# A change to a kernel

A Trainium2 kernel in Tile for eight cores. Each change is traced through the code before it is run; then its result is given, and at the end why.

## The inputs

From the reference program:

~~~python
D_MODEL = 1024
BATCH = 1
SEQ = 512
DEPTH = 1
CHUNK = 64
D_MIX = D_MODEL
RET_WIDTH = D_MIX // 2
RET_HEADS = 4
RET_HEAD_DIM = RET_WIDTH // RET_HEADS
POOL_WIDTH = D_MIX - RET_WIDTH
POOL_WINDOWS = (2, 4, 8, 16)
POOL_GROUPS = len(POOL_WINDOWS)
POOL_GROUP_WIDTH = POOL_WIDTH // POOL_GROUPS
D_IN = 4 * RET_WIDTH + POOL_WIDTH
ROPE_BASE = 10000.0
N_EXPERTS = 32
TOP_K = 4
D_FF_EXPERT = D_MODEL
SWIGLU_LIMIT = 7.0
SWIGLU_ALPHA = 1.702
MOE_BLOCK = 128
EPS = 1e-6
kernel_name = "hybrid_retention_pool_moe_block"
_drawn_inputs = setup_float32
def setup_float32(seed: int = 0) -> dict:
    key = jax.random.key(0)
    ks = jax.random.split(key, 16)
    f32 = jnp.float32
    L, E, D, F = DEPTH, N_EXPERTS, D_MODEL, D_FF_EXPERT
    return {
        "x": jax.random.normal(ks[0], (BATCH, SEQ, D), f32),
        "norm_mix_w": 1.0 + 0.02 * jax.random.normal(ks[1], (L, D), f32),
        "w_in": jax.random.normal(ks[2], (L, D, D_IN), f32) * D ** -0.5,
        "ret_norm_w": 1.0 + 0.02 * jax.random.normal(ks[3], (L, RET_WIDTH), f32),
        "w_pool": jax.random.normal(ks[4], (L, POOL_GROUPS, POOL_GROUP_WIDTH, POOL_GROUP_WIDTH), f32) * POOL_GROUP_WIDTH ** -0.5,
        "pool_scale": 1.0 + 0.02 * jax.random.normal(ks[5], (L, POOL_WIDTH), f32),
        "w_out": jax.random.normal(ks[6], (L, D_MIX, D), f32) * D_MIX ** -0.5,
        "norm_ffn_w": 1.0 + 0.02 * jax.random.normal(ks[7], (L, D), f32),
        "w_router": jax.random.normal(ks[8], (L, D, E), f32) * D ** -0.5,
        "b_router": 0.01 * jax.random.normal(ks[9], (L, E), f32),
        "w_gu": jax.random.normal(ks[10], (L, E, D, 2 * F), f32) * D ** -0.5,
        "b_gu": 0.02 * jax.random.normal(ks[11], (L, E, 2 * F), f32),
        "w_down": jax.random.normal(ks[12], (L, E, F, D), f32) * F ** -0.5,
        "b_down": 0.02 * jax.random.normal(ks[13], (L, E, D), f32),
        "norm_final_w": 1.0 + 0.02 * jax.random.normal(ks[14], (D,), f32),
    }
def setup_float32(seed=0):
    import zlib
    import numpy as np
    out = dict(_drawn_inputs(seed))
    spreads = {}
    factors = {'ret_norm_w': 3.325, 'b_gu': 6.197, 'b_down': 7.044, 'norm_final_w': 2.87}
    for name, (base, spread) in spreads.items():
        noise = np.random.default_rng([zlib.crc32(name.encode()), seed]).standard_normal(out[name].shape)
        drawn = base * np.exp(spread * noise) if base else spread * noise
        out[name] = __import__('jax').numpy.asarray(drawn.astype(out[name].dtype))
    for name, factor in factors.items():
        out[name] = (out[name] * factor).astype(out[name].dtype)
    return out
def setup_inputs():
    return {k: jnp.asarray(v).astype(jnp.bfloat16) for k, v in setup_float32(0).items()}
~~~

## The kernel

This version passes the check below. Parts that the changes do not touch are left out, as marked.

~~~python
import numpy as np
import ml_dtypes
from concourse import bass, mybir
from concourse.libnrt import PhysicalAddress, get_dma_mask_from_physical, logical_to_physical_core_id
BF = mybir.dt.bfloat16
H16 = mybir.dt.float16
I32 = mybir.dt.int32
F32 = mybir.dt.float32
AF = mybir.ActivationFunctionType
OP = mybir.AluOpType
G8 = [list(range(8))]
EPS = 1e-6
CAP = 104
NWU, NWD, NW2 = 14, 8, 8
AHEAD = 3.1
HOLD = 12
def input_shard_spec():
    e8 = ("core_a", "core_b", "hbm")
    return {
        "w_gu": (None, e8, None, None),
        "b_gu": (None, e8, None),
        "w_down": (None, e8, None, None),
    }
def _tables():
    half = 64
# ... lines 26 to 63 left out
def kernel(tc, ins, outs):
# ... lines 65 to 72 left out
    V, S, P_, TE = nc.vector, nc.scalar, nc.gpsimd, nc.tensor
    def after(inst, prev, why):
        tc.add_manual_dep(inst.ins, prev.ins.name, mybir.DependencyInfo(mybir.DependencyClass.Sync, mybir.DependencyReason.DATA), reason=why)
    with tc.sbuf_pool(name="cst", bufs=1) as cp, \
            tc.sbuf_pool(name="wu", bufs=NWU) as wup, \
            tc.sbuf_pool(name="wd", bufs=NWD) as wdp:
        def T(shape, dt, name):
            return cp.tile(shape, dt, name=name)
# ... lines 81 to 89 left out
        def A(shape, dt, name):
            return ap.tile(shape, dt, name=name)
# ... lines 92 to 111 left out
        wfn = A([128, 512], BF, "wfn")
        wfl = T([128, 512], BF, "wfl")
        bdn = T([32, 1024], BF, "bdn")
        wo = A([128, 2, 1024], BF, "wo")
# ... lines 116 to 124 left out
        chain, held = [], []
        def paced(out, in_):
            i = D(out=out, in_=in_)
            if held:
                after(i, held.pop(), "the gates go first")
            ahead = 0.0
            for prev, us in chain[::-1]:
                ahead += us
                if ahead >= AHEAD:
                    after(i, prev, "load pacing")
                    break
            chain.append((i, max(0.2, np.prod(out.shape) * 2 / 330e3)))
        def load_win(b):
            D(out=win[b][:], in_=w_in[0, bass.ds(s * 512, 512), bass.ds(h * 128 + b * 512, 128)].rearrange("(j p) c -> p j c", p=128))
        def load_x(u):
            st = s if u == 0 else s1
            D(out=xa[:, 2 * u:2 * u + 2], in_=x[0, bass.ds(st * 256, 256), bass.ds(s * 512, 512)].rearrange("(a p) c -> p a c", p=128))
        load_x(0)
# ... lines 143 to 161 left out
        def late_small():
            paced(nrow[:, 0], ins["norm_ffn_w"][0:1, :])
            paced(nrow[:, 1], ins["norm_final_w"][:].rearrange("(o c) -> o c", o=1))
            paced(br[:], ins["b_router"][0:1, :])
            paced(bgr[:], ins["b_gu"][0].rearrange("e (b p) -> (e b) p", p=128))
        wu, wd = {}, {}
        seq = []
        for e in range(4):
            seq += [("u", e, g, gl) for g in range(4) for gl in range(2)]
            seq += [("q" if e == 3 else "d", e, g, 0) for g in range(4)]
        pools = {}
        def ring(kd, e, g, gl):
            i = g * 2 + gl
            return pools["late"] if (kd == "u" and ((e == 1 and i >= 6) or (e == 2 and i < NW2 - 2))) else wup
        def load(n):
            for _ in range(n):
                if not seq:
                    return
                kd, e, g, gl = seq.pop(0)
                if kd == "d":
                    t = wdp.tile([128, 2, 1024], BF, name="wd")
                    src = ins["w_down"][0, e, g * 256:g * 256 + 256, :].rearrange("(j p) c -> p j c", p=128)
                    wd[e, g] = t
                else:
                    t = ring(kd, e, g, gl).tile([128, 8, 256], BF, name="wu")
                    src = ins["w_gu"][0, e] if kd == "u" else ins["w_down"][0, e]
                    c0 = gl * 1024 + g * 256
                    src = src[:, c0:c0 + 256].rearrange("(j p) c -> p j c", p=128)
                    if kd == "u":
                        wu[e, g, gl] = t
                    else:
                        wd[e, g] = t
                nj = src.shape[1] // 2
# ... lines 195 to 210 left out
        NX = (776, 1152)
# ... lines 212 to 218 left out
        def route(src, dst, node):
            a, b = (logical_to_physical_core_id(k, node, trn_type="TRN2") for k in (src, dst))
            return get_dma_mask_from_physical(a, b), PhysicalAddress.from_phys(b)
        def swap(i):
            for arm in tc.SwitchCoreId([mybir.EngineType.Pool], n=256):
                me, node = arm.logical, arm.node_id_4
                eng, to = route(me, me ^ 1, node)
                cc.remote_dma(rcvt[i][:], sndt[i][:], remote_sem=sems[9 + i], pid=to.pnc, routing_id=to.rid, dma_engine_mask=eng)
                cc.wait_inc(sems[9 + i], bin(route(me ^ 1, me, node)[0]).count("1"), acquire=[rcvt[i][:]])
        def bcast(n, dst, src, **kw):
            return cc.remote_dma_broadcast_einops(dst, src, remote_sem=sems[n], **kw)
        cols = T([128, 4], F32, "cols")
        cols2 = T([128, 2], F32, "cols2")
        bgc = T([128, 64], F32, "bgc")
        x1h = T([128, 512], BF, "x1h")
        x1l = T([128, 512], BF, "x1l")
# ... lines 235 to 237 left out
        V.tensor_copy(out=identb[:], in_=ident)
# ... lines 239 to 242 left out
        banks = [pp.tile([128, 512], F32, name=f"bank{i}") for i in range(6)]
        if True:
# ... lines 245 to 247 left out
            def ps():
                turn[0] += 1
                return banks[turn[0] % 6]
            def tp(dt):
                return pt.tile([128, 512], F32, name="tp")[:].bitcast(dt)
            def heat(n, bank=4):
                for i in range(n):
                    TE.matmul(banks[bank][:], warm[:, 0:128], warm[:], start=True, stop=True)
# ... lines 256 to 269 left out
            rrow = A([128, 256], F32, "rrow")
            nwb = cols[:].unsqueeze(2).broadcast_to([128, 4, 128])
            msnd = snd[0][:, 768:776].bitcast(F32)
            mrcv = rcv[0][:, 768:776].bitcast(F32)
            tps = {}
            def square(t):
                S.activation(out=sqd[:, 0:512], in_=xa[:, t], func=AF.Square, accum_out=msnd[:, (t + 2) % 4:(t + 2) % 4 + 1])
            def turn_x(u):
                tps[u] = tp(BF)
                for a in range(2):
                    for j in range(4):
                        c0 = (a * 4 + j) * 128
                        TE.transpose(tps[u][:, c0:c0 + 128], xa[:, 2 * u + a, j * 128:j * 128 + 128], identb[:])
            def evac_x(u):
                for a in range(2):
                    c0 = u * 256 + a * 128
                    V.tensor_copy(out=xT[:, :, c0:c0 + 128], in_=tps[u][:, a * 512:a * 512 + 512].rearrange("p (j c) -> p j c", j=4))
            def fold(b, eng=P_):
                eng.tensor_tensor(out=wn[b][:, 0:2], in0=win[b][:, 0:2], in1=nwb[:, 0:2], op=OP.mult)
                V.tensor_tensor(out=wn[b][:, 2:4], in0=win[b][:, 2:4], in1=nwb[:, 2:4], op=OP.mult)
            def norm_rows():
                for i, dst in enumerate((wfn, wfl)):
                    acc = ps()
                    for hf in range(2):
                        TE.matmul(acc[hf * 64:hf * 64 + 64, :], ones[0:1, 0:64], nrow[:, i, hf * 512:hf * 512 + 512],
                                  start=True, stop=True, tile_position=(0, hf * 64))
                    S.copy(out=dst[:], in_=acc[:])
# ... lines 297 to 300 left out
            def proj_T(acc, b, c0, n):
                for j in range(4):
                    TE.matmul(acc[:, 0:n], wn[b][:, j, :], xT[:, j, c0:c0 + n], start=j == 0, stop=j == 3)
            def rope_apply(acc, c0, n, dst, nm, rope=rope):
                c = A([128, n], F32, nm + "c")
                r = A([128, n], F32, nm + "s")
                sl = slice(c0, c0 + n)
                V.tensor_tensor(out=c[:], in0=acc[:, sl], in1=rope[:, 0, sl], op=OP.mult)
                V.tensor_tensor(out=r[0:64], in0=acc[64:128, sl], in1=rope[64:128, 1, sl], op=OP.mult)
                V.tensor_tensor(out=r[64:128], in0=acc[0:64, sl], in1=rope[0:64, 1, sl], op=OP.mult)
                V.tensor_tensor(out=dst, in0=c[:], in1=r[:], op=OP.add)
            def natural(acc, b, tiles):
                for t in tiles:
                    for j in range(4):
                        TE.matmul(acc[:, t * 128:t * 128 + 128], xT[:, j, t * 128:t * 128 + 128], wn[b][:, j, :], start=t + j == 0, stop=j == 3, skip_group_check=True)
# ... lines 316 to 323 left out
            def score(m):
                acc = tp(F32)
                n0 = 128 if m == 1 else 0
                TE.matmul(acc[:, n0:256], kT[:, m * 128:m * 128 + 128], qT[:, n0:256], start=True, stop=True)
                V.scalar_tensor_tensor(out=sT[:, m, n0:256], in0=acc[:, n0:256], scalar=rstd[:, m:m + 1], in1=mask[m], op0=OP.mult, op1=OP.mult)
# ... lines 329 to 336 left out
            heat(2)
            def add(acc, c0, n, src):
                TE.matmul(acc[:, c0:c0 + n], identb[:], src, start=False, stop=True, skip_group_check=True)
            proj_T(lacc, 1, 256, 256)
# ... lines 341 to 347 left out
            S.copy(out=rope[64:128, 0], in_=rope[0:64, 0])
            V.tensor_scalar(out=rope[64:128, 1], in0=rope[0:64, 1], scalar1=-1.0, scalar2=None, op0=OP.mult)
            natural(vacc, 2, (0, 1, 2, 3))
            S.copy(out=snd[1][:, 0:256], in_=vacc[:, 256:512])
# ... lines 352 to 358 left out
            S.copy(out=snd[1][:, 1024:1152], in_=pacc[:, 128:256])
            add(kacc, 0, 256, rcv[0][:, 0:256])
            add(lacc, 0, 256, rcv[0][:, 256:512])
            add(qacc, 0, 256, rcv[0][:, 512:768])
            kosb = A([128, 256], F32, "kosb")
            S.copy(out=kosb[:], in_=lacc[:, 0:256])
            V.tensor_tensor(out=ms[:, 0:2], in0=msnd[:, 2:4], in1=mrcv[:, 0:2], op=OP.add)
            V.tensor_tensor(out=ms[:, 2:4], in0=msnd[:, 0:2], in1=mrcv[:, 2:4], op=OP.add)
            S.activation(out=lnm[:], in_=ms[:], func=AF.Ln, bias=epsc[:], scale=1.0 / 1024)
            S.activation(out=rstd[:], in_=lnm[:], func=AF.Exp, scale=-0.5)
            S.activation(out=mse[:], in_=lnm[:], func=AF.Exp)
            rope_apply(kacc, 0, 256, kT[:, 0:256], "k")
            for t in range(2):
                V.tensor_scalar(out=dg[:, t], in0=ident, scalar1=rstd[:, t:t + 1], scalar2=None, op0=OP.mult)
            rope_apply(qacc, 0, 256, qT[:], "q")
            V.tensor_tensor(out=rstd[:, 2:4], in0=rstd[:, 2:4], in1=tab[:, 896:898], op=OP.mult)
            swap(1)
            c_, r_ = A([128, 256], F32, "lc"), A([128, 256], F32, "ls")
            P_.tensor_tensor(out=c_[:], in0=kosb[:], in1=rope[:, 0, 256:512], op=OP.mult)
            P_.tensor_tensor(out=r_[0:64], in0=kosb[64:128], in1=rope[64:128, 1, 256:512], op=OP.mult)
            P_.tensor_tensor(out=r_[64:128], in0=kosb[0:64], in1=rope[0:64, 1, 256:512], op=OP.mult)
            P_.tensor_tensor(out=kT[:, 256:512], in0=c_[:], in1=r_[:], op=OP.add)
            for t in range(2):
                P_.tensor_scalar(out=dge[:, t], in0=identb[:], scalar1=mse[:, t:t + 1], scalar2=EPS, op0=OP.mult, op1=OP.mult)
# ... lines 383 to 387 left out
            score(1)
            add(vacc, 0, 512, rcv[1][:, 0:512])
            for t in range(4):
                S.activation(out=v[:, t], in_=vacc[:, t * 128:t * 128 + 128], func=AF.Copy, scale=rstd[:, t:t + 1])
            add(gacc, 0, 256, rcv[1][:, 512:768])
            add(pacc, 0, 256, rcv[1][:, 768:1024])
            add(pacc, 384, 128, rcv[1][:, 1024:1152])
            V.tensor_tensor(out=gw[:], in0=gacc[:, 0:256], in1=rrow[:], op=OP.mult)
            score(2)
            score(3)
            S.activation(out=sg[:], in_=gw[:], func=AF.Exp, scale=-1.0)
            for t in (0, 1, 3):
                S.activation(out=p[:, t], in_=pacc[:, t * 128:t * 128 + 128], func=AF.Copy, scale=rstd[:, t:t + 1])
            pc2 = tp(BF)
            TE.transpose(pc2[:, 0:2], small2[:], identb[0:2, 0:2])
            V.tensor_copy(out=cols2[:], in_=pc2[:, 0:2])
            oT = banks[0]
            for m in range(4):
                n0 = 128 if m == 1 else 0
                TE.matmul(oT[:, n0:256], v[:, m], sT[:, m, n0:256], start=m == 0, stop=m == 3, skip_group_check=True)
            pq = banks[1]
# ... lines 409 to 411 left out
            TE.matmul(pq[:, 128:256], p[:, 0], band[1], start=False, stop=True)
            S.activation(out=osq, in_=oT[:, 0:256], func=AF.Square)
            V.tensor_copy(out=pl, in_=pq[:, 0:256])
            V.tensor_scalar(out=sg[:], in0=sg[:], scalar1=1.0e18, scalar2=None, op0=OP.min)
            oms = banks[2]
            for t in range(2):
# ... lines 418 to 421 left out
            heat(2, 5)
            S.activation(out=orr[:], in_=oms[:, 0:256], func=AF.Ln)
            S.activation(out=sg[:], in_=sg[:], func=AF.Ln, bias=one1[:])
            V.scalar_tensor_tensor(out=orr[:], in0=orr[:], scalar=0.5, in1=sg[:], op0=OP.mult, op1=OP.add)
            S.activation(out=mine[:, 1], in_=pm[:, 0:256], func=AF.Copy, scale=cols2[:, 0:1])
            V.scalar_tensor_tensor(out=gw[:], in0=gw[:], scalar=cols2[:, 1:2], in1=oT[:, 0:256], op0=OP.mult, op1=OP.mult)
            S.activation(out=orr[:], in_=orr[:], func=AF.Exp, scale=-1.0)
            V.tensor_tensor(out=mine[:, 0], in0=gw[:], in1=orr[:], op=OP.mult)
            par = A([128, 2, 1024], H16, "par")
            accs = [banks[1], banks[3], banks[5], banks[4]]
            for kd in (1, 0):
                for a in range(2):
                    for hf in range(2):
                        acc = accs[a * 2 + hf]
                        TE.matmul(acc[:], mine[:, kd, a * 128:a * 128 + 128], wo[:, kd, hf * 512:hf * 512 + 512], start=kd == 1, stop=kd == 0)
                        if kd == 0 and hf == 0:
                            S.copy(out=par[:, a, 0:512], in_=acc[:])
                        elif kd == 0:
# ... lines 440 to 446 left out
            TE.transpose(bt[:, 0:64], bgr[:], identb[0:64, 0:64])
            bv = bgc[:].rearrange("p (e g k f) -> p e k g f", e=4, g=4, k=2)
            bs = bt[:, 0:64].rearrange("p (e k g f) -> p e k g f", e=4, k=2, g=4)
            for e in range(4):
                V.tensor_copy(out=bv[:, e, 0], in_=bs[:, e, 0])
                V.tensor_scalar(out=bv[:, e, 1], in0=bs[:, e, 1], scalar1=1.0, scalar2=None, op0=OP.add)
            x1 = A([128, 512], F32, "x1")
            x1p = ps()
            blocks = [(hf, sg_) for hf in range(2) for sg_ in range(2)]
            TE.matmul(x1p[:], identb[:], xo[:], start=True, stop=False, skip_group_check=True)
            for a in range(2):
                for b, (hf, sg_) in enumerate(blocks):
                    c0 = (sg_ * 2 + a) * 32
                    TE.matmul(x1p[b * 32:b * 32 + 32, :], con[:, 3, c0:c0 + 32], mrec[:, a, hf * 512:hf * 512 + 512],
                              start=False, stop=a == 1, tile_position=(0, b * 32), skip_group_check=True)
            sq = sqd[:, 0:512]
            ssq = A([128, 1], F32, "ssq")
            S.activation(out=sq, in_=x1p[:], func=AF.Square, accum_out=ssq[:])
            V.tensor_copy(out=x1[:], in_=x1p[:])
            mp = ps()
            TE.matmul(mp[:, 0:1], hsum[:], ssq[:], start=True, stop=True)
            r1 = A([128, 1], F32, "r1")
            S.activation(out=r1[:], in_=mp[:, 0:1], func=AF.Ln, bias=epsc[:])
            S.activation(out=r1[:], in_=r1[:], func=AF.Exp, scale=-0.5)
            h2 = A([128, 512], H16, "h2")
            V.scalar_tensor_tensor(out=h2[:], in0=x1[:], scalar=r1[:], in1=wfn[:], op0=OP.mult, op1=OP.mult)
# ... lines 473 to 485 left out
            top = A([64, 8], F32, "top")
            V.max(out=top[:], in_=lg[0:64, 0:32])
            nmx = A([64, 1], F32, "nmx")
            V.tensor_scalar(out=nmx[:], in0=top[:, 0:1], scalar1=-1.0, scalar2=None, op0=OP.mult)
            ex = A([64, 32], F32, "ex")
            last_exp = S.activation(out=ex[:], in_=lg[0:64, 0:32], func=AF.Exp, bias=nmx[:])
            after(S.preload_act_table_set("sigmoid_and_others"), last_exp, "table order")
            gm = A([64, 32], F32, "gm")
# ... lines 494 to 496 left out
            gates = A([64, 32], H16, "gates")
            gates_i = V.tensor_scalar(out=gates[:], in0=gm[:], scalar1=gs[:], scalar2=None, op0=OP.mult)
            chain.clear()
            held.extend([gates_i] * 4)
# ... lines 501 to 512 left out
            xb = x1
            V.tensor_tensor(out=xb[:], in0=x1[:], in1=bd[:], op=OP.add)
            S.copy(out=x1h[:], in_=xb[:])
            P_.tensor_tensor(out=x1l[:], in0=xb[:], in1=x1h[:], op=OP.subtract)
            mk = A([128, 4, 4], BF, "mk")
            V.tensor_scalar(out=mk[:], in0=gsel[:], scalar1=0.0, scalar2=None, op0=OP.is_gt)
            rk = ps()
            rk3 = rk[:, 0:16].rearrange("p (j e) -> p j e", j=4)
            TE.matmul(rk3, tri, mk[:], start=True, stop=False)
            for j in range(3):
                TE.matmul(rk3[:, j + 1:4, :], ones[:], mk[:, j:j + 1, :].broadcast_to([128, 3 - j, 4]), start=False, stop=j == 2)
            ct = ps()
            for j in range(4):
                TE.matmul(ct[:, 0:4], ones[:], mk[:, j, :], start=j == 0, stop=j == 3)
            heat(4, 3)
            V.tensor_tensor(out=rank[:], in0=rk3, in1=mk[:], op=OP.mult)
            V.tensor_scalar(out=cnt[:], in0=ct[0:1, 0:4], scalar1=1.0, scalar2=float(CAP), op0=OP.max, op1=OP.min)
            V.tensor_reduce(out=most[:, 0:1], in_=ct[:, 0:4], op=OP.max, axis=mybir.AxisListType.X)
        ms_cm.__exit__(None, None, None)
        pa_cm.__exit__(None, None, None)
        with tc.sbuf_pool(name="wu2", bufs=NW2) as wup2, tc.sbuf_pool(name="pb", bufs=2) as bp, tc.sbuf_pool(name="pt2", bufs=1) as ap2, \
                tc.manual_schedule(engines={mybir.EngineType.PE, mybir.EngineType.Activation, mybir.EngineType.DVE}):
            pools["late"] = wup2
            load(NW2 + 4)
            selp, upp, dnp = banks[0:2], banks[2:4], banks[4:6]
            GT, Y, regs = {}, {}, {}
            def reg(e):
                n = TE.value_load(cnt[0:1, e:e + 1], min_val=1, max_val=CAP)
                regs[e] = TE.shape_register(e)
                TE.move_shape([regs[e]], [[(1, n)]])
            def dyn(apx, e):
                return apx.shape_from_register(regs[e]) if e in regs else apx
            onehot = {}
            def plan(e):
                Pm = bp.tile([128, 4, CAP], BF, name="P")
                V.tensor_tensor(out=Pm[:], in0=iota[:, 0:CAP].unsqueeze(1).broadcast_to([128, 4, CAP]),
                                in1=rank[:, :, e].unsqueeze(2).broadcast_to([128, 4, CAP]), op=OP.is_equal)
                Pg = bp.tile([128, 4, CAP], H16, name="Pg")
                P_.tensor_tensor(out=Pg[:], in0=Pm[:],
                                 in1=gsel[:, :, e].unsqueeze(2).broadcast_to([128, 4, CAP]), op=OP.mult)
                onehot[e] = (Pm, Pg)
            def select(e):
                Pm = onehot[e][0]
                xg = bp.tile([128, 8, CAP], BF, name="xg")
                for q in range(2):
                    acc = selp[q]
                    for kb in range(4):
                        for j in range(4):
                            TE.matmul(dyn(acc[:, kb * CAP:kb * CAP + CAP], e), h2all[:, j, q, kb * 128:kb * 128 + 128],
                                      dyn(Pm[:, j, :], e), start=j == 0, stop=j == 3)
                    S.copy(out=xg[:, q * 4:q * 4 + 4, :].rearrange("p a b -> p (a b)"), in_=acc[:, 0:4 * CAP])
                return xg
            def up_mm(e, g, xg, fill):
                a3 = upp[g % 2][:, 0:4 * CAP].rearrange("p (a b) -> p a b", a=4)
                for gl in range(2):
                    for f in range(2):
                        for j in range(8):
                            TE.matmul(dyn(a3[:, gl * 2 + f, :], e), wu[e, g, gl][:, j, f * 128:f * 128 + 128], dyn(xg[:, j, :], e),
                                      start=j == 0, stop=j == 7)
                        if fill:
                            fill.pop(0)()
                load(2)
                t4 = bp.tile([128, 4, CAP], BF, name="t4")
                sg_ = bp.tile([128, 2, CAP], BF, name="sig")
                bias = bgc[:, e * 16 + g * 4:e * 16 + g * 4 + 4].unsqueeze(2).broadcast_to([128, 4, CAP])
                V.tensor_tensor(out=t4[:], in0=a3, in1=bias, op=OP.add)
                V.tensor_scalar(out=t4[:, 0:2], in0=t4[:, 0:2], scalar1=7.0, scalar2=None, op0=OP.min)
                sgi = S.activation(out=sg_[:], in_=t4[:, 0:2], func=AF.Sigmoid, scale=1.702)
                return t4, sg_, sgi
            def up_mid(t4):
                V.tensor_scalar(out=t4[:, 2:4], in0=t4[:, 2:4], scalar1=8.0, scalar2=-6.0, op0=OP.min, op1=OP.max)
                V.tensor_tensor(out=t4[:, 2:4], in0=t4[:, 2:4], in1=t4[:, 0:2], op=OP.mult)
            def up(e, xg, fill):
                act = bp.tile([128, 8, CAP], BF, name="act")
                prev = None
                def flush():
                    pt4, psg, pg = prev
                    V.tensor_tensor(out=act[:, pg * 2:pg * 2 + 2, :], in0=pt4[:, 2:4], in1=psg[:], op=OP.mult)
                for g in range(4):
                    t4, sg_, sgi = up_mm(e, g, xg, fill)
                    if prev:
                        flush()
                    up_mid(t4)
                    if g == 1 and e < 3:
                        plan(e + 1)
                    prev = (t4, sg_, g)
                flush()
                return act, sgi
            def gtrans(e):
                Pg = onehot[e][1]
                gt_ = tp(H16)
                for j in range(4):
                    TE.transpose(gt_[0:CAP, j * 128:j * 128 + 128], Pg[:, j, :], ident)
                g_ = T([CAP, 4, 128], H16, f"GT{e}")
                S.copy(out=g_[:].rearrange("p a b -> p (a b)"), in_=gt_[0:CAP, 0:512])
                GT[e] = g_
            def down(e, act):
                yt = bp.tile([128, 8, CAP], BF, name="yt")
                for f0, f1 in ((0, 6), (6, 8)):
                    for b in range(2):
                        for f in range(f0, f1):
                            for d in range(4):
                                db = b * 4 + d
                                TE.matmul(dyn(dnp[b][:, d * CAP:d * CAP + CAP], e), wd[e, f // 2][:, f % 2, db * 128:db * 128 + 128],
                                          dyn(act[:, f, :], e), start=f + d == 0, stop=f == 7, skip_group_check=True)
                for b in range(2):
                    S.copy(out=yt[:, b * 4:b * 4 + 4, :].rearrange("p a b -> p (a b)"), in_=dnp[b][:, 0:4 * CAP])
                load(4)
                return yt
            def ytrans(e, yt):
                yp = tp(BF)
                for db in range(8):
                    TE.transpose(yp[0:CAP, db * 128:db * 128 + 128], yt[:, db, :], identb[:])
                y = T([CAP, 1024], BF, f"y{e}")
                V.tensor_copy(out=y[:], in_=yp[0:CAP, :])
                Y[e] = y
            def scatter(n, es):
                hf, j = n // 4, n % 4
                acc = pt.tile([128, 512], F32, name="tp")
                dst = part0[:, j, hf * 512:hf * 512 + 512]
                ident_add = es == (2,) and j % 2
                if ident_add:
                    TE.matmul(acc[:], identb[:], dst, start=True, stop=False)
                for i, e in enumerate(es):
                    TE.matmul(acc[:], GT[e][:, j, :], Y[e][:, hf * 512:hf * 512 + 512], start=i == 0 and not ident_add, stop=i == len(es) - 1)
                if es == (2,) and not ident_add:
                    V.tensor_tensor(out=dst, in0=acc[:], in1=dst, op=OP.add)
                elif j % 2:
                    S.copy(out=dst, in_=acc[:])
                else:
                    V.tensor_copy(out=dst, in_=acc[:])
            def where(q):
                hf, c = q // 2, q % 2
                return hf, slice(hf * 64, hf * 64 + 64), slice(c * 256, c * 256 + 256), fins[c]
            def pre(q):
                hf, rows, cs, fin = where(q)
                for i, t in enumerate((x1h, x1l)):
                    TE.matmul(fin[rows, 0:256], identb[:, rows], t[:, cs], start=i == 0, stop=False, tile_position=(0, hf * 64))
            fins = selp
            part0 = ap2.tile([128, 4, 1024], BF, name="part0")
            plan(0)
            reg(0)
            xg = select(0)
            yts = {}
            for e in range(4):
                nop = lambda: None
                warm_up = lambda: [TE.matmul(upp[0][:], warm[:, 0:128], warm[:], start=True, stop=True) for _ in range(3)]
                sc = [lambda n=n: scatter(n, (0, 1) if e == 2 else (2,)) for n in range(8)]
                if e == 0:
                    fill = []
                elif e == 1:
                    fill = [nop] * 3 + [lambda: ytrans(0, yts[0])]
                elif e == 2:
                    fill = [nop] * 3 + [lambda: ytrans(1, yts[1]), nop] + sc
                else:
                    scatter(0, (2,))
                    scatter(1, (2,))
                    fill = []
                    for c in sc[2:]:
                        fill += [nop, c]
                    fill = fill[1:] + [lambda q=q: pre(q) for q in range(4)] + [warm_up]
                act, sgi = up(e, xg, fill)
                if e == 1:
                    im = bcast(11, mosts[:], most[:], repeat="R p f -> S p R f")
                    cc.wait_inc(sems[11], im, acquire=[mosts[:]])
                    V.tensor_reduce(out=peak[:], in_=mosts[0:1, :, 0], op=OP.max, axis=mybir.AxisListType.X)
                if e < 3:
                    reg(e + 1)
                    xg = select(e + 1)
                    gtrans(e)
                    if e == 2:
                        gtrans(3)
                    yts[e] = down(e, act)
                if e == 2:
                    ytrans(2, yts[2])
            sq2 = ap2.tile([128, 512], BF, name="sq2")
            s2 = ap2.tile([128, 4], F32, name="s2")
            V.memset(s2[:], 0.0)
            scb = [[pt.tile([128, 512], F32, name="tp") for _ in range(2)], upp]
            mp = dnp[0]
            def finish(q, inc):
                cc.wait_inc(sems[3 + q], inc, acquire=[rec[q][:]])
                hf, rows, cs, fin = where(q)
                for j in range(4):
                    TE.matmul(fin[rows, 0:256], con[:, 4 + j // 2, (j % 2) * 64:(j % 2) * 64 + 64], rec[q][:, j, :],
                              start=False, stop=j == 3, tile_position=(0, hf * 64))
                S.activation(out=sq2[rows, cs], in_=fin[rows, 0:256], func=AF.Square, accum_out=s2[rows, q:q + 1])
            parts, incs = {}, {}
            def dn_mm(q, fs):
                for f in fs:
                    TE.matmul(dnp[q % 2][0:CAP, 0:256], act[:, f, :], wd[3, q][:, f, :], start=f == 0, stop=f == 7)
            def combine(q):
                yq = bp.tile([CAP, 256], BF, name="yq")
                S.copy(out=yq[:], in_=dnp[q % 2][0:CAP, 0:256])
                return yq
            def send(q, yq):
                part = bp.tile([128, 4, 256], BF, name="part")
                cq = slice(q * 256, q * 256 + 256)
                for b in range(2):
                    bank = scb[q % 2][b]
                    b3 = bank[:].rearrange("p (a c) -> p a c", a=2)
                    ident_add = b == 0 and q == 3
                    if ident_add:
                        TE.matmul(b3, identb[:], part0[:, 0:2, cq], start=True, stop=False, skip_group_check=True)
                    for jj in range(2):
                        TE.matmul(b3[:, jj], GT[3][:, b * 2 + jj, :], yq[:], start=jj == 0 and not ident_add, stop=jj == 1, skip_group_check=True)
                    if ident_add:
                        i = S.copy(out=part[:, 0:2, :], in_=b3)
                    else:
                        V.tensor_tensor(out=part[:, 2 * b:2 * b + 2, :], in0=b3, in1=part0[:, 2 * b:2 * b + 2, cq], op=OP.add)
                if q == 3:
                    after(S.preload_act_table_set("natural_log_exp_and_others"), i, "table order")
                incs[q] = bcast(3 + q, rec[q][:], part[:], rearrange="R (S p) j f -> S (R p) j f", sizes={"S": 8})
            dn_mm(0, range(6))
            dn_mm(0, (6, 7))
            yq0 = combine(0)
            dn_mm(1, range(8))
            yq1 = combine(1)
            send(0, yq0)
            dn_mm(2, range(8))
            yq2 = combine(2)
            send(1, yq1)
            dn_mm(3, range(8))
            yq3 = combine(3)
            send(2, yq2)
            send(3, yq3)
            def total(q):
                TE.matmul(mp[:, 0:1], hsum[:], s2[:, q:q + 1], start=q == 0, stop=q == 3)
            finish(0, incs[0])
            finish(1, incs[1])
            total(0)
            finish(2, incs[2])
            total(1)
            finish(3, incs[3])
            total(2)
            total(3)
            r_ = T([128, 1], F32, "r2")
            S.activation(out=r_[:], in_=mp[:, 0:1], func=AF.Ln, bias=epsc[:])
            S.activation(out=r_[:], in_=r_[:], func=AF.Exp, scale=-0.5)
            fo = T([128, 512], BF, "fo")
            for c in range(2):
                cs = slice(c * 256, c * 256 + 256)
                V.scalar_tensor_tensor(out=fo[:, cs], in0=fins[c][:, 0:256], scalar=r_[:], in1=wfl[:, cs], op0=OP.mult, op1=OP.mult)
        for arm in tc.SwitchCoreId([mybir.EngineType.Pool], n=256):
            me, node = arm.logical, arm.node_id_4
            root, rank_ = me - me % 8, me % 8
            mask_, to = route(me, root, node)
            for c in range(2):
                cc.remote_dma(fall[c][:, rank_, :], fo[:, c * 256:c * 256 + 256], remote_sem=sems[7 + c],
                              pid=to.pnc, routing_id=to.rid, dma_engine_mask=mask_)
            if rank_ == 0:
                n = sum(bin(route(root + k, root, node)[0]).count("1") for k in range(8))
                for c in range(2):
                    cc.wait_inc(sems[7 + c], n, acquire=[fall[c][:]])
        for c in range(2):
            for hf in range(2):
                eng = nc.sync if hf == 0 else nc.scalar
                c0 = hf * 512 + c * 256
                eng.dma_start(out=out[0, :, c0:c0 + 256].rearrange("(q r) c -> q r c", r=8), in_=fall[c][hf * 64:hf * 64 + 64])
        cm.__exit__(None, None, None)
        top_load = nc.values_load(peak[0:1, 0:1], min_val=0, max_val=512)
        with tc.If(top_load > CAP, preferred_fallthrough_block=True):
            with tc.sbuf_pool(name="over", bufs=1) as op_:
                def O(shape, dt, name):
                    return op_.tile(shape, dt, name=name)
                hT, ac, ov = O([128, 8, 512], BF, "hT"), O([128, 8, 512], BF, "ac"), O([128, 4, 1024], BF, "ov")
                wt = O([128, 8, 1024], BF, "wt")
                xl, lin, sgm = (O([128, 512], BF, n) for n in ("oxl", "olin", "osg"))
                gm = O([128, 4], F32, "ogm")
                rec2, every = O([128, 4, 1024], BF, "rec2"), O([128, 8, 512], BF, "every")
                V.memset(ov[:], 0.0)
                pool_, dnb, mp2 = banks[2:4], banks[5], banks[4]
                for kb in range(8):
                    tr = pt.tile([128, 512], F32, name="tp")[:].bitcast(H16)
                    for j in range(4):
                        TE.transpose(tr[:, j * 128:j * 128 + 128], h2all[:, j, kb // 4, kb % 4 * 128:kb % 4 * 128 + 128], ident)
                    V.tensor_copy(out=hT[:, kb], in_=tr[:, 0:512])
                for e in range(4):
                    V.scalar_tensor_tensor(out=gm[:], in0=rank[:, :, e], scalar=float(CAP), in1=gsel[:, :, e], op0=OP.is_gt, op1=OP.mult)
                    for g in range(4):
                        w4 = wt[:, :, g % 2 * 512:g % 2 * 512 + 512].rearrange("p k (a c) -> p k a c", a=2)
                        for gl in range(2):
                            c0 = gl * 1024 + g * 256
                            D(out=w4[:, :, gl], in_=ins["w_gu"][0, e][:, c0:c0 + 256].rearrange("(j p) c -> p j c", p=128))
                        for f in range(2):
                            for gl in range(2):
                                for kb in range(8):
                                    TE.matmul(pool_[gl][:], w4[:, kb, gl, f * 128:f * 128 + 128], hT[:, kb], start=kb == 0, stop=kb == 7)
                            b0 = e * 16 + g * 4 + f
                            V.tensor_scalar(out=xl[:], in0=pool_[0][:], scalar1=bgc[:, b0:b0 + 1], scalar2=7.0, op0=OP.add, op1=OP.min)
                            V.tensor_scalar(out=lin[:], in0=pool_[1][:], scalar1=bgc[:, b0 + 2:b0 + 3], scalar2=8.0, op0=OP.add, op1=OP.min)
                            S.activation(out=sgm[:], in_=xl[:], func=AF.Sigmoid, scale=1.702)
                            V.scalar_tensor_tensor(out=lin[:], in0=lin[:], scalar=-6.0, in1=xl[:], op0=OP.max, op1=OP.mult)
                            V.tensor_tensor(out=ac[:, g * 2 + f], in0=lin[:], in1=sgm[:], op=OP.mult)
                    D(out=wt[:], in_=ins["w_down"][0, e].rearrange("(f p) c -> p f c", p=128))
                    for j in range(4):
                        for hf in range(2):
                            for f in range(8):
                                TE.matmul(dnb[:], ac[:, f, j * 128:j * 128 + 128], wt[:, f, hf * 512:hf * 512 + 512], start=f == 0, stop=f == 7)
                            dst = ov[:, j, hf * 512:hf * 512 + 512]
                            V.scalar_tensor_tensor(out=dst, in0=dnb[:], scalar=gm[:, j:j + 1], in1=dst, op0=OP.mult, op1=OP.add)
                with tc.collective(replica_groups=G8, shared_outs=[rec2[:], every[:]], sems=2) as c2:
                    n = c2.remote_dma_broadcast_einops(rec2[:], ov[:], remote_sem=c2.sems[0], rearrange="R (S p) j f -> S (R p) j f", sizes={"S": 8})
# ... lines 816 to 818 left out
                    for c in range(2):
                        cs = slice(c * 256, c * 256 + 256)
                        for hf in range(2):
                            rows = slice(hf * 64, hf * 64 + 64)
                            c0 = hf * 512 + c * 256
                            for j in range(4):
                                TE.matmul(dnb[rows, 0:256], con[:, 4 + j // 2, (j % 2) * 64:(j % 2) * 64 + 64], rec2[:, j, c0:c0 + 256],
                                          start=j == 0, stop=j == 3, tile_position=(0, hf * 64))
                        V.tensor_copy(out=y2[:, cs], in_=dnb[:, 0:256])
                        V.tensor_tensor(out=y2[:, cs], in0=y2[:, cs], in1=banks[c][:, 0:256], op=OP.add)
                    S.activation(out=ac[:, 0], in_=y2[:], func=AF.Square, accum_out=s3[:])
                    TE.matmul(mp2[:, 0:1], hsum[:], s3[:], start=True, stop=True)
                    S.activation(out=r_[:], in_=mp2[:, 0:1], func=AF.Ln, bias=epsc[:])
                    S.activation(out=r_[:], in_=r_[:], func=AF.Exp, scale=-0.5)
                    V.scalar_tensor_tensor(out=fo[:], in0=y2[:], scalar=r_[:], in1=wfl[:], op0=OP.mult, op1=OP.mult)
                    n = c2.remote_dma_broadcast_einops(every[:], fo[:], remote_sem=c2.sems[1], repeat="R p f -> S p R f")
                    c2.wait_inc(c2.sems[1], n, acquire=[every[:]])
                for hf in range(2):
                    D(out=out[0, :, hf * 512:hf * 512 + 512].rearrange("(q r) c -> q r c", r=8), in_=every[hf * 64:hf * 64 + 64])
        pst_cm.__exit__(None, None, None)
        psum_cm.__exit__(None, None, None)
~~~

## The check

Each version is built for the chip and then run in the instruction-level simulator with its race detector on. The run must end, and the outputs must be finite and agree with the reference within bounds. A version can fail by a data race, a semaphore race, a deadlock, NaN or inf, wrong values, a read of memory that it has not written, or a refusal by the build. The simulator fills memory that was never written with NaN and refuses most reads of bytes that still belong to an earlier tile. Tile gives a tile its slot at its first write; tiles of one tag take their slots in the order in which the code first writes them, while other ready work may be reordered; a deadlock over slots is found when the kernel is built.

## Change 1, to the kernel above

~~~diff
--- before.py
+++ after.py
@@ -589,6 +589,11 @@
                     pt4, psg, pg = prev
                     V.tensor_tensor(out=act[:, pg * 2:pg * 2 + 2, :], in0=pt4[:, 2:4], in1=psg[:], op=OP.mult)
                 for g in range(4):
+                    if e == 3 and g == 3:
+                        flush()
+                        prev = None
+                        sgi = up_last(xg, fill, act)
+                        break
                     t4, sg_, sgi = up_mm(e, g, xg, fill)
                     if prev:
                         flush()
@@ -596,8 +601,31 @@
                     if g == 1 and e < 3:
                         plan(e + 1)
                     prev = (t4, sg_, g)
-                flush()
+                if prev:
+                    flush()
                 return act, sgi
+            def up_last(xg, fill, act):
+                t4 = bp.tile([128, 4, CAP], BF, name="t4")
+                sg_ = bp.tile([128, 2, CAP], BF, name="sig")
+                bias = bgc[:, 60:64].unsqueeze(2).broadcast_to([128, 4, CAP])
+                for gl in range(2):
+                    a3 = upp[1 - gl][:, 0:2 * CAP].rearrange("p (a b) -> p a b", a=2)
+                    for f in range(2):
+                        for j in range(8):
+                            TE.matmul(dyn(a3[:, f, :], 3), wu[3, 3, gl][:, j, f * 128:f * 128 + 128], dyn(xg[:, j, :], 3),
+                                      start=j == 0, stop=j == 7)
+                        if fill:
+                            fill.pop(0)()
+                    half = t4[:, gl * 2:gl * 2 + 2]
+                    V.tensor_tensor(out=half, in0=a3, in1=bias[:, gl * 2:gl * 2 + 2], op=OP.add)
+                    if gl == 0:
+                        V.tensor_scalar(out=half, in0=half, scalar1=7.0, scalar2=None, op0=OP.min)
+                        sgi = S.activation(out=sg_[:], in_=half, func=AF.Sigmoid, scale=1.702)
+                        V.tensor_tensor(out=sg_[:], in0=half, in1=sg_[:], op=OP.mult)
+                    else:
+                        V.tensor_scalar(out=half, in0=half, scalar1=8.0, scalar2=-6.0, op0=OP.min, op1=OP.max)
+                        V.tensor_tensor(out=act[:, 6:8, :], in0=half, in1=sg_[:], op=OP.mult)
+                return sgi
             def gtrans(e):
                 Pg = onehot[e][1]
                 gt_ = tp(H16)
@@ -670,7 +698,7 @@
                     fill = []
                     for c in sc[2:]:
                         fill += [nop, c]
-                    fill = fill[1:] + [lambda q=q: pre(q) for q in range(4)] + [warm_up]
+                    fill = fill[1:] + [lambda q=q: pre(q) for q in range(4)]
                 act, sgi = up(e, xg, fill)
                 if e == 1:
                     im = bcast(11, mosts[:], most[:], repeat="R p f -> S p R f")
@@ -697,7 +725,8 @@
                     TE.matmul(fin[rows, 0:256], con[:, 4 + j // 2, (j % 2) * 64:(j % 2) * 64 + 64], rec[q][:, j, :],
                               start=False, stop=j == 3, tile_position=(0, hf * 64))
                 S.activation(out=sq2[rows, cs], in_=fin[rows, 0:256], func=AF.Square, accum_out=s2[rows, q:q + 1])
-            parts, incs = {}, {}
+            parts = [ap2.tile([128, 4, 256], BF, name=f"part{q}") for q in range(4)]
+            incs = {}
             def dn_mm(q, fs):
                 for f in fs:
                     TE.matmul(dnp[q % 2][0:CAP, 0:256], act[:, f, :], wd[3, q][:, f, :], start=f == 0, stop=f == 7)
@@ -706,7 +735,7 @@
                 S.copy(out=yq[:], in_=dnp[q % 2][0:CAP, 0:256])
                 return yq
             def send(q, yq):
-                part = bp.tile([128, 4, 256], BF, name="part")
+                part = parts[q]
                 cq = slice(q * 256, q * 256 + 256)
                 for b in range(2):
                     bank = scb[q % 2][b]
@@ -724,9 +753,10 @@
                     after(S.preload_act_table_set("natural_log_exp_and_others"), i, "table order")
                 incs[q] = bcast(3 + q, rec[q][:], part[:], rearrange="R (S p) j f -> S (R p) j f", sizes={"S": 8})
             dn_mm(0, range(6))
+            dn_mm(1, range(4))
             dn_mm(0, (6, 7))
             yq0 = combine(0)
-            dn_mm(1, range(8))
+            dn_mm(1, range(4, 8))
             yq1 = combine(1)
             send(0, yq0)
             dn_mm(2, range(8))
@@ -738,21 +768,26 @@
             send(3, yq3)
             def total(q):
                 TE.matmul(mp[:, 0:1], hsum[:], s2[:, q:q + 1], start=q == 0, stop=q == 3)
+            fw = ap2.tile([128, 512], F32, name="fw")
+            def weigh(c):
+                cs = slice(c * 256, c * 256 + 256)
+                V.tensor_tensor(out=fw[:, cs], in0=fins[c][:, 0:256], in1=wfl[:, cs], op=OP.mult)
             finish(0, incs[0])
             finish(1, incs[1])
             total(0)
             finish(2, incs[2])
+            weigh(0)
             total(1)
             finish(3, incs[3])
+            weigh(1)
             total(2)
             total(3)
             r_ = T([128, 1], F32, "r2")
             S.activation(out=r_[:], in_=mp[:, 0:1], func=AF.Ln, bias=epsc[:])
             S.activation(out=r_[:], in_=r_[:], func=AF.Exp, scale=-0.5)
             fo = T([128, 512], BF, "fo")
-            for c in range(2):
-                cs = slice(c * 256, c * 256 + 256)
-                V.scalar_tensor_tensor(out=fo[:, cs], in0=fins[c][:, 0:256], scalar=r_[:], in1=wfl[:, cs], op0=OP.mult, op1=OP.mult)
+            V.tensor_scalar(out=fo[:, 0:256], in0=fw[:, 0:256], scalar1=r_[:], scalar2=None, op0=OP.mult)
+            S.activation(out=fo[:, 256:512], in_=fw[:, 256:512], func=AF.Copy, scale=r_[:])
         for arm in tc.SwitchCoreId([mybir.EngineType.Pool], n=256):
             me, node = arm.logical, arm.node_id_4
             root, rank_ = me - me % 8, me % 8
~~~

### Trace

1. Hunks in order.
 (a) `up`: at e=3, g=3 it flushes early, sets `prev = None`, calls `up_last`, breaks; the final flush becomes conditional.
 (b) `up_last`: new; tags "t4" and "sig" of pool `bp`, PSUM banks upp[1] then upp[0], columns 0:208, bgc 60:64, act rows 6:8, wu[3,3,gl].
 (c) `warm_up` leaves the fill list of e=3.
 (d) `parts`: four tiles [128,4,256] BF from `ap2`, named by `f"part{q}"`; the two-slot tag "part" of `bp` goes.
 (e) `send` takes `part = parts[q]`.
 (f) `dn_mm(1, range(4))` moves ahead of `dn_mm(0, (6, 7))`.
 (g) `fw` F32 in `ap2` and `weigh(c)`; fo is now written half by VectorE, half by ScalarE.

2. (a) Does the control flow leave a piece of act unwritten? Trips: g=0 sets prev=0; g=1 flushes 0; g=2 flushes 1 and leaves prev=2. At g=3 `flush()` writes act rows 4:6, `prev = None`, `up_last` writes `act[:, 6:8, :]`, and the break follows. `if prev:` is false, so nothing is flushed twice. `sgi` comes from the return value. For e<3 prev is (.., 3) at the end and flush runs. All eight rows are written.

3. Is the lost `load(2)` needed? seq holds 4 × 12 = 48 entries. After the late pool opens, calls ask for 12, then 8 for each of experts 0 to 2 (24), then 4 in each of three `down` calls (12): 48 before expert 3 starts, without counting anything earlier. The queue is empty by then; nothing is lost.

4. (b) Do indices and banks agree? Old bias start: 3*16 + 3*4 = 60, and `bgc[:, 60:64]` matches; gl=0 takes 60:62, gl=1 takes 62:64. Bank for gl=0 is upp[1], last used by g=1 and read by its bias add; for gl=1 it is upp[0], last read by g=2's bias add. Each f has start at j=0. The second f's start clears bits over the bank, but f=0 has finished its chain and the PSUM page of the Trainium skill says only bits are cleared, not data. The VectorE read of upp[1] runs beside TensorE writes to upp[0], a different bank.

5. Columns past the runtime count n stay stale: are they finite and written? The columns 0:208 of both banks were already read whole by g=1 and g=2 through `a3`, so no new PSUM bytes are exposed. The later matmul uses all of act as the stationary operand, whose stale columns become stale rows of yq, cancelled by zeros in GT[3]. The products are x·sig, then times the clipped linear half: the same factors as before in another order.

6. In-place `out=sg_[:], in0=half, in1=sg_[:]`: it follows the Sigmoid that writes sg_, a tracked read after write, and ScalarE waits only on VectorE's earlier min. VectorE then waits for gl=1 from TensorE, which waits on neither of them beyond older reads. No cycle. Slots for "t4" and "sig" (two each): g=2's tiles had their last reads in the flush emitted before, so the new tiles get slots.

7. (c) Fill arithmetic: six pairs give 12, minus the first is 11, plus four `pre` is 15. Pops: four per g, so g=0..2 take 0..11, with pre(0) at 11; `up_last` takes pre(1), pre(2), pre(3), and its fourth test finds the list empty. Every `pre` runs before any `finish`, which uses `start=False`. Closed by `if fill:`.

8. (d) Who owns the name "part0"? The kernel already has
 `part0 = ap2.tile([128, 4, 1024], BF, name="part0")`,
 and the new list's q=0 element is `ap2.tile([128, 4, 256], BF, name="part0")`. Same pool, opened with `bufs=1`. Does the name decide the slot group? `T` and `A` call `cp.tile(shape, dt, name=name)` from a single line, in bufs=1 pools, for dozens of tiles alive together, so the tiles are told apart by name; and `bp.tile(..., name="t4")` rotates over two slots under one name. So the name acts as the tag, and both tiles share one slot sized to the larger, 8192 bytes.

9. What does the second "part0" need for its slot? Tile gives a slot at first write, and the slot is free only after every access of the old tile. The old part0 is first written by `scatter(0, (0, 1))` in e=2's fill. The first write of parts[0] is in `send(0, yq0)`, b=0:
 `V.tensor_tensor(out=part[:, 2 * b:2 * b + 2, :], in0=b3, in1=part0[:, 2 * b:2 * b + 2, cq], op=OP.add)`.
 For q=0, b=0, `ident_add` is false (it needs q == 3), so this line runs. It reads old part0 rows 0:2, columns 0:256, and writes the new tile. The release of part0 waits on this very instruction, and on later ones: b=1 of q=0, both halves of q=1 and q=2, and for q=3 the matmul on `part0[:, 0:2, cq]` and the b=1 add.

10. Can an order avoid it? The instruction needs a slot that is released only after the instruction itself has run. VectorE and TensorE are also under `tc.manual_schedule`, so send(1..3)'s reads lie behind it on VectorE. With one slot no order works. It depends on no data and no timing: a cycle over slots, found while the kernel is built. The names part1 to part3 are free of any clash.

11. (f) Do two open accumulation groups hurt? dnp[0] holds f=0..5 open while dnp[1] gets f=0..3: banks 4 and 5. Bits are per bank, so the second start does not touch the first group. The sums f=4..7 follow with `start` false. act rows 0:6 are written by the flushes before. Harmless.

12. (g) Is each fins bank whole when weighed? fins[0] is finished by q=0 and q=2, and `weigh(0)` comes after `finish(2, incs[2])`; fins[1] by q=1 and q=3, with `weigh(1)` after `finish(3, incs[3])`. `weigh` has one PSUM input and one SBUF input, legal for VectorE. Its read shares a bank with the ScalarE Square, which Tile's bank tracking orders. `AF.Copy` with `scale=r_[:]` has the same form as the v evacuation, and the ScalarE page of the Trainium skill lists copy as filler in every table set. The overflow branch reads `banks[c]`, unscaled as before.

13. Space: `bp` loses 2 × 2048, `ap2` gains fw 2048 and parts; the pools in the left-out lines (partly left out) prevent a total. Nothing is concluded from it.

14. Weighing: the arithmetic changes, the bank split, the reordered down matmuls and the early weighing all hold. The new tile list reuses the name "part0" in a one-slot pool while the old tile is still an operand of the first write to the new one. This is certain on every schedule and met at build, before any value is computed. The forecast is a deadlock over a tile slot.

Verdict before the run: it deadlocks (chance of passing: 4 in 100).

### Result

The version deadlocked.

~~~text
concourse.bass_interp.DeadlockException: Deadlock detected!
Tile part0_2930 (needed by I-2956, InstTensorTensor from kernel.py::751) is waiting for a slot of tag 'part0' (without tag= or offset=, a tile's tag is its name) of pool 'pt2' (bufs=1); all of that tag's slots are held by part0_1688.
If the tiles on a line above must be live at the same time, raise bufs= for their tag or give some of them another tag.
Core 0, ins I-2959, InstTensorTensor from kernel.py::751 deadlocked waiting for instruction I-2956, InstTensorTensor from kernel.py::751 to start in instruction I-2959
Core 0, ins I-2960, InstRemoteDMABroadcastHostgenTriggerAnt from kernel.py::229 deadlocked waiting for instruction I-2959, InstTensorTensor from kernel.py::751 to complete in instruction I-2960
Core 0, ins I-2960, InstRemoteDMABroadcastHostgenTriggerAnt from kernel.py::229 deadlocked waiting for instruction I-2956, InstTensorTensor from kernel.py::751 to complete in instruction I-2960
Core 0, ins I-2973, InstTensorTensor from kernel.py::751 deadlocked waiting for instruction I-2959, InstTensorTensor from kernel.py::751 to start in instruction I-2973
Core 0, ins I-2977, InstRemoteDMABroadcastHostgenTriggerAnt from kernel.py::229 deadlocked waiting for instruction I-2960, InstRemoteDMABroadcastHostgenTriggerAnt from kernel.py::229 to start in instruction I-2977
Core 0, ins I-2988, InstMatmult from kernel.py::747 deadlocked waiting for instruction I-2956, InstTensorTensor from kernels/tile
~~~

## Trying a fix

Steps 8 and 9 found this fault: part0_2930 is `parts[0]`, part0_1688 is the [128, 4, 1024] tile, and I-2956 at line 751 is the add needing both in pool 'pt2' (bufs=1). The list needs unused names; renaming it alone keeps all four send buffers.

~~~diff
--- before.py
+++ after.py
@@ -726,5 +726,5 @@
                               start=False, stop=j == 3, tile_position=(0, hf * 64))
                 S.activation(out=sq2[rows, cs], in_=fin[rows, 0:256], func=AF.Square, accum_out=s2[rows, q:q + 1])
-            parts = [ap2.tile([128, 4, 256], BF, name=f"part{q}") for q in range(4)]
+            parts = [ap2.tile([128, 4, 256], BF, name=f"sendpart{q}") for q in range(4)]
             incs = {}
             def dn_mm(q, fs):
~~~

With tags of their own, the four send tiles never wait for `part0`, and the other names in `ap2` are distinct. The extra tag costs 2048 bytes per partition; against the original kernel the growth is 8192 + 2048 - 4096 = 6144 bytes. The total rests on left-out tiles, so space is the main risk. The split banks and early weighing, traced as sound, now run for the first time. Chance of passing: 87 in 100.

The patched version passed the check.

The run confirms that distinct names end the wait for a slot, and that the version fits and computes right values in the simulator; it was not run on a chip. The patch cures the fault for the check. It adds no order and gives up no overlap and no part of the change, at the price of 2048 more bytes per partition. Renaming the older `part0`, or an explicit tag, would serve as well. No run tested a hunk alone.

## Why change 1 failed

The deciding rule is Tile's, stated in the message: "without tag= or offset=, a tile's tag is its name". With `bufs=1` a repeated name is one slot, and an instruction that reads the old tile cannot be the first write of the new one. Before the change, `part` came from pool `bp` under the name "part", so nothing clashed.

On a chip. The build stops while the instructions are being ordered, so no program exists and nothing reaches a chip.

The trace in hindsight. Steps 8 to 10 decided it. Step 8 inferred that the name acts as the tag; the message confirms it.

Step 5 holds: the three factors are the same and only the order of the multiplications differs, which can change the rounding. Step 8 is wrong in one detail: `A` calls `ap.tile`, not `cp.tile`, and the line that opens its pool is not printed; the inference about names does not need it. Step 10 is wrong in another: not all of the later reads of `part0` are on VectorE, since for q=3 the identity matmul reads `part0[:, 0:2, cq]` on TensorE, as step 9 says. The cycle stands without it. Step 3's 12 + 24 + 12 = 48 agrees with 4 × 12 entries of `seq`, though part of `load` is left out.

The patched version keeps `up_last`, the split `dn_mm(1, ...)` and `weigh`, and together they pass in the simulator. Step 13's space doubt is settled too: that version builds.

To carry over. When a change adds tiles to a Tile pool without tag= or offset=, compare each name, generated ones included, with the names already used in that pool. A repeated name is a repeated tag. With bufs=1 the tiles then share one slot, which the new tile gets only after the last use of the old one, so an instruction that reads the old tile while first writing the new one can never get its slot.
